# A change to a kernel

A Trainium2 kernel in raw Bass. Each change is traced through the code before it is run; then its result is given, and at the end why.

## The inputs

From the reference program:

~~~python
D_MODEL = 1024
BATCH = 1
SEQ = 256
DEPTH = 1
N_META = 16
EPS = 1e-6
MLA_HEADS = 8
Q_LORA = 384
KV_LORA = 256
QK_NOPE = 64
QK_ROPE = 32
V_DIM = 64
ROPE_BASE = 10000.0
Q_BLOCK = 128
LRU_WIDTH = D_MODEL
LRU_BLOCKS = 8
LRU_BW = LRU_WIDTH // LRU_BLOCKS
CONV_WIDTH = 4
LRU_C = 8.0
N_EXPERTS = 32
TOP_K = 4
D_FF = D_MODEL
SWIGLU_ALPHA = 1.702
SWIGLU_LIMIT = 7.0
EXPERT_BLOCK = 128
OFF_CQ = 0
OFF_CKV = OFF_CQ + Q_LORA
OFF_KR = OFF_CKV + KV_LORA
OFF_RX = OFF_KR + QK_ROPE
OFF_RG = OFF_RX + LRU_WIDTH
OFF_GATE = OFF_RG + LRU_WIDTH
D_IN = OFF_GATE + 2 * D_MODEL
kernel_name = 'hybrid_mla_rglru_moe_meta'
_drawn_inputs = setup_inputs
def setup_inputs(seed: int = 0) -> dict:
    key = jax.random.key(seed)
    ks = jax.random.split(key, 32)
    f32 = jnp.float32
    def nrm(k, shape, scale):
        return jax.random.normal(k, shape, f32) * scale
    def gain(k, shape):
        return 1.0 + 0.01 * jax.random.normal(k, shape, f32)
    L = DEPTH
    a0 = jax.random.uniform(ks[13], (L, LRU_WIDTH), f32, 0.9, 0.999)
    return {
        'x': nrm(ks[0], (BATCH, SEQ, D_MODEL), 1.0),
        'meta_tokens': nrm(ks[1], (N_META, D_MODEL), 1.0),
        'norm_mix_g': gain(ks[2], (L, D_MODEL)),
        'w_in': nrm(ks[3], (L, D_MODEL, D_IN), D_MODEL ** -0.5),
        'b_gate': nrm(ks[4], (L, 2 * D_MODEL), 0.02),
        'q_norm_g': gain(ks[5], (L, Q_LORA)),
        'w_uq': nrm(ks[6], (L, Q_LORA, MLA_HEADS * (QK_NOPE + QK_ROPE)), Q_LORA ** -0.5),
        'kv_norm_g': gain(ks[7], (L, KV_LORA)),
        'w_ukv': nrm(ks[8], (L, KV_LORA, MLA_HEADS * (QK_NOPE + V_DIM)), KV_LORA ** -0.5),
        'w_ao': nrm(ks[9], (L, MLA_HEADS * V_DIM, D_MODEL), (MLA_HEADS * V_DIM) ** -0.5),
        'conv_w': nrm(ks[10], (L, CONV_WIDTH, LRU_WIDTH), CONV_WIDTH ** -0.5),
        'conv_b': nrm(ks[11], (L, LRU_WIDTH), 0.02),
        'w_rg_a': nrm(ks[12], (L, LRU_BLOCKS, LRU_BW, LRU_BW), LRU_BW ** -0.5),
        'b_rg_a': nrm(ks[14], (L, LRU_WIDTH), 0.02),
        'w_rg_x': nrm(ks[15], (L, LRU_BLOCKS, LRU_BW, LRU_BW), LRU_BW ** -0.5),
        'b_rg_x': nrm(ks[16], (L, LRU_WIDTH), 0.02),
        'rg_lambda': jnp.log(a0) - jnp.log1p(-a0),
        'w_ro': nrm(ks[17], (L, LRU_WIDTH, D_MODEL), LRU_WIDTH ** -0.5),
        'w_out': nrm(ks[18], (L, D_MODEL, D_MODEL), D_MODEL ** -0.5),
        'norm_ffn_g': gain(ks[19], (L, D_MODEL)),
        'w_router': nrm(ks[20], (L, D_MODEL, N_EXPERTS), D_MODEL ** -0.5),
        'b_router': nrm(ks[21], (L, N_EXPERTS), 0.01),
        'w_up': nrm(ks[22], (L, N_EXPERTS, D_MODEL, 2 * D_FF), D_MODEL ** -0.5),
        'b_up': nrm(ks[23], (L, N_EXPERTS, 2 * D_FF), 0.02),
        'w_down': nrm(ks[24], (L, N_EXPERTS, D_FF, D_MODEL), D_FF ** -0.5),
        'b_down': nrm(ks[25], (L, N_EXPERTS, D_MODEL), 0.02),
        'norm_final_g': gain(ks[26], (D_MODEL,)),
    }
def setup_inputs(seed=0):
    import zlib
    import numpy as np
    out = dict(_drawn_inputs(seed))
    spreads = {}
    factors = {'b_gate': 3.245,
     'q_norm_g': 4.503,
     'kv_norm_g': 3.686,
     'b_rg_a': 33.802,
     'b_rg_x': 13.977,
     'b_up': 5.218,
     'b_down': 20.99,
     'norm_final_g': 176.431,
     'conv_b': 3.084,
     'norm_ffn_g': 3.097,
     'b_router': 4.33}
    for name, (base, spread) in spreads.items():
        noise = np.random.default_rng([zlib.crc32(name.encode()), seed]).standard_normal(out[name].shape)
        drawn = base * np.exp(spread * noise) if base else spread * noise
        out[name] = __import__('jax').numpy.asarray(drawn.astype(out[name].dtype))
    for name, factor in factors.items():
        out[name] = (out[name] * factor).astype(out[name].dtype)
    return out
~~~

## The kernel

This version passes the check below. Parts that the changes do not touch are left out, as marked.

~~~python
import math
from contextlib import ExitStack
import numpy as np
import concourse.bass as bass
from concourse import mybir
F32 = mybir.dt.float32
I32 = mybir.dt.int32
ALU = mybir.AluOpType
ACT = mybir.ActivationFunctionType
AX_X = mybir.AxisListType.X
P = 128
D = 1024
N_META = 16
SEQ = 256
T = SEQ + N_META
# ... lines 16 to 18 left out
NOPE, ROPE, VD = 64, 32, 64
QD = NOPE + ROPE
# ... lines 21 to 23 left out
E = 32
TOP_K = 4
F = 1024
# ... lines 27 to 33 left out
KT = D // P
QT = Q_LORA // P
KVT = KV_LORA // P
TT = SEQ // P
# ... lines 38 to 42 left out
CAP = 64
BLOCKS = SEQ // CAP
UNROLL = 4
GROUPS = E // UNROLL
PER_EXPERT = 12
NCOL = E * BLOCKS + UNROLL
# ... lines 49 to 56 left out
CA = {}
_n = 0
for _name, _w in (("ident", 128), ("ones", 128), ("mask", 272), ("rot", 32), ("cos", T), ("sin", T)):
# ... lines 60 to 62 left out
CB = {}
_n = 0
for _name, _w in (("upper", 128), ("slot_id", 128), ("pick", NCOL), ("block_base", NCOL)):
    CB[_name] = (_n, _n + _w)
    _n += _w
NCB = _n
def constants():
    a = np.zeros((P, NCA), np.float32)
    a[:, slice(*CA["ident"])] = np.eye(P, dtype=np.float32)
    a[:, slice(*CA["ones"])] = 1.0
    q, k = np.arange(P)[:, None], np.arange(P)[None, :]
    a[:, CA["mask"][0] + 144:CA["mask"][1]] = np.where(k <= q, 0.0, MASKED)
    half = ROPE // 2
    rot = np.zeros((ROPE, ROPE), np.float32)
# ... lines 77 to 79 left out
    a[NOPE:QD, slice(*CA["rot"])] = rot
    inv = (np.float32(ROPE_BASE) ** (-np.arange(0, ROPE, 2, dtype=np.float32) / np.float32(ROPE))).astype(np.float32)
    ang = np.arange(T, dtype=np.float32)[:, None] * inv[None, :]
    a[NOPE:QD, slice(*CA["cos"])] = np.tile(np.cos(ang).astype(np.float32).T, (2, 1))
    a[NOPE:QD, slice(*CA["sin"])] = np.tile(np.sin(ang).astype(np.float32).T, (2, 1))
    b = np.zeros((P, NCB), np.float32)
# ... lines 86 to 92 stand in the diff
    loads = [("in", 0, 256), ("in", 256, 256), ("in", 512, 160), ("in", OFF_RX, 256), ("in", OFF_RG, 256),
             ("uq", 0, 384), ("uq", 384, 384), ("ukv", 0, 1024), ("gates", 0, 2)]
    for p in range(1, 4):
        loads += [("in", OFF_RX + 256 * p, 256), ("in", OFF_RG + 256 * p, 256), ("gates", 2 * p, 2)]
    for p in range(5):
# ... lines 98 to 105 left out
def layer(nc, x_in, meta_in, vec_in, ca_in, cb_in, w_in, w_uq, w_ukv, w_ao, w_rg_a, w_rg_x, w_ro, w_out,
          norm_ffn_g, w_router, b_router, w_up, b_up, w_down, b_down, norm_final_g, out):
    with ExitStack() as ctx:
        def sb(name, shape, dt=F32):
            return ctx.enter_context(nc.sbuf_tensor(name, shape, dt))
        def sem(name):
            return ctx.enter_context(nc.semaphore(name))
        ring = sb("ring", [P, SLOTS, SLOT])
        X = sb("X", [P, TT, D])
# ... lines 115 to 119 left out
        ps = ctx.enter_context(nc.psum_tensor("ps", [P, 8, 512], F32))
        at = [0]
        def view(n, start=None):
            a = at[0] if start is None else start
            if start is None:
                at[0] += n
            assert a + n <= WORK, (a, n)
            return work[:, a:a + n]
        xnT = view(KT * T).rearrange("p (k t) -> p k t", k=KT)
        qh = view(HEADS * SEQ).rearrange("p (h t) -> p h t", h=HEADS)
# ... lines 130 to 132 left out
        cq = view(QT * SEQ).rearrange("p (k t) -> p k t", k=QT)
        ckv_at = at[0]
        ckv = view(KVT * T).rearrange("p (k t) -> p k t", k=KVT)
        oT = view(4 * SEQ).rearrange("p (k t) -> p k t", k=4)
# ... lines 137 to 143 left out
        xg = view(2 * SEQ).rearrange("p (k t) -> p k t", k=2)
        ug = view(2 * SEQ).rearrange("p (k t) -> p k t", k=2)
        gel_at = at[0]
        gel = view(KT * SEQ).rearrange("p (k t) -> p k t", k=KT)
        PT = view(2 * 384, cq_at).rearrange("p (b k q) -> p b k q", b=2, k=3)
        S = view(2 * T, ckv_at).rearrange("p (b t) -> p b t", b=2)
        xs = view(3 * D, rg_at).rearrange("p (k d) -> p k d", k=3)
        metab = view(D, rg_at + 3 * D)
        sqq = view(QT * SEQ, rg_at + 4 * D - 768).rearrange("p (k t) -> p k t", k=QT)
        sqk = view(KVT * T, cq_at + 1312).rearrange("p (k t) -> p k t", k=KVT)
        rq = view(SEQ, rg_at + 1100)
        rk = view(T, rg_at + 1100 + SEQ)
        ropeu = view(2 * SEQ, gel_at + 6 * SEQ).rearrange("p (k t) -> p k t", k=2)
        q_at = KT * T
        vec_rows = view(P, q_at)[0:NVEC, :]
        mT = view(KT * SEQ, rg_at).rearrange("p (k t) -> p k t", k=KT)
        ta = view(4 * SEQ, rg_at + 2 * (T + 3) + 10 * T).rearrange("p (k t) -> p k t", k=4)
        at[0] = 0
        xn2 = view(TT * D).rearrange("p (i d) -> p i d", i=TT)
        gfin = view(D)
        posm = view(TT * NCOL).rearrange("p (i n) -> p i n", i=TT)
        gate = view(TT * NCOL).rearrange("p (i n) -> p i n", i=TT)
        lg = view(TT * E).rearrange("p (i e) -> p i e", i=TT)
        selm = view(TT * E).rearrange("p (i e) -> p i e", i=TT)
        tmp = view(6 * E).rearrange("p (k e) -> p k e", k=6)
        assert at[0] <= q_at + HEADS * SEQ
        at[0] = q_at + HEADS * SEQ
        gffn = view(D)
# ... lines 172 to 186 stand in the diff
        act_h = view(512)
        actT = view(512).rearrange("p (j t) -> p j t", j=4)
        y = view(512)
        assert at[0] <= gel_at
        hT_at = gel_at
        hT = view(KT * SEQ, hT_at).rearrange("p (i k t) -> p i k t", i=TT, k=KT)
        sqx = xn2
        sqf = view(TT * D, hT_at).rearrange("p (i d) -> p i d", i=TT)
        flag_i = sb("flag_i", [1, 1], I32)
        ident = ca[:, slice(*CA["ident"])]
        ones = ca[:, slice(*CA["ones"])]
        maskc = ca[:, slice(*CA["mask"])]
        rotm = ca[NOPE:QD, slice(*CA["rot"])]
        cosT = ca[NOPE:QD, slice(*CA["cos"])]
        sinT = ca[NOPE:QD, slice(*CA["sin"])]
        upper = cb[:, slice(*CB["upper"])]
        slot_id = cb[:, slice(*CB["slot_id"])]
        pick_e = cb[:, slice(*CB["pick"])]
        block_base = cb[:, slice(*CB["block_base"])]
# ... lines 206 to 234 left out
        cmax = col(2)
# ... lines 236 to 238 left out
        slot_loaded = [sem(f"slot_loaded{s}") for s in range(SLOTS)]
        weights_used = sem("weights_used")
        const_in, ident_in, vec_in_s, x_in0, x_in1 = (
            sem(n) for n in ("const_in", "ident_in", "vec_in_s", "x_in0", "x_in1"))
        meta_in_s, moe_in, bdn_in, gfin_in = (
            sem(n) for n in ("meta_in_s", "moe_in", "bdn_in", "gfin_in"))
        dve_chain = sem("dve_chain")
        vecT_done, vec_read, vec_ready, softplus_in, sp_exp = (
            sem(n) for n in ("vecT_done", "vec_read", "vec_ready", "softplus_in", "sp_exp"))
        hc_ready, ssx_set, x0_sumsq, x0_var, x0_std = (
            sem(n) for n in ("hc_ready", "ssx_set", "x0_sumsq", "x0_var", "x0_std"))
        x0s_ready, x_sumsq, x_var, x_std, rsx_ready = (
            sem(n) for n in ("x0s_ready", "x_sumsq", "x_var", "x_std", "rsx_ready"))
        x1s_ready, ms_ready, xT_done, xT_read, xT_read_dve = (
            sem(n) for n in ("x1s_ready", "ms_ready", "xT_done", "xT_read", "xT_read_dve"))
        xs_read = sem("xs_read")
        proj_done, proj_read, lora_sq, lora_sum, lora_var = (
            sem(n) for n in ("proj_done", "proj_read", "lora_sq", "lora_sum", "lora_var"))
        lora_std, lora_ready, krot_done, qrot_done, rope_ready = (
            sem(n) for n in ("lora_std", "lora_ready", "krot_done", "qrot_done", "rope_ready"))
        scores_done, scores_read, rowmax_ready, exp_done, probs_ready = (
            sem(n) for n in ("scores_done", "scores_read", "rowmax_ready", "exp_done", "probs_ready"))
        probsT_done, probsT_ready, attn_done, attn_ready = (
            sem(n) for n in ("probsT_done", "probsT_ready", "attn_done", "attn_ready"))
        conv_ready, gelu_arg, gelu_tanh, gelu_free, lru_tanh = (
            sem(n) for n in ("conv_ready", "gelu_arg", "gelu_tanh", "gelu_free", "lru_tanh"))
        lru_arg, lru_sqrt, recurrence_done = (
            sem(n) for n in ("lru_arg", "lru_sqrt", "recurrence_done"))
        branch_done, branch_read, out_done, h_half, h_sumsq = (
            sem(n) for n in ("branch_done", "branch_read", "out_done", "h_half", "h_sumsq"))
        h_var, h_std, xn2_ready = (
            sem(n) for n in ("h_var", "h_std", "xn2_ready"))
        wr_ready, hT_done, hT_ready, hT_ready2, logits_done = (
            sem(n) for n in ("wr_ready", "hT_done", "hT_ready", "hT_ready2", "logits_done"))
        mask_ready, gexp_done, pos_done, pos_done_read, gate_ready = (
# ... lines 274 to 281 stand in the diff
            sem(n) for n in ("lin_ready", "act_ready", "actT_done", "actT_ready", "y_ready"))
        scat_done, scat_added = (
            sem(n) for n in ("scat_done", "scat_added"))
        last_scat, last_added, f_sumsq, f_var, f_std = (
            sem(n) for n in ("last_scat", "last_added", "f_sumsq", "f_var", "f_std"))
        fin_ready, out_stored = (
            sem(n) for n in ("fin_ready", "out_stored"))
# ... lines 289 to 304 left out
        hosts = hosts[2:] + [("gr", i) for i in range(KT)]
# ... lines 306 to 312 left out
        def _(spe):
            for k in range(3):
                src = x_in[0, P * k:P * k + P, :] if k < 2 else meta_in[:, :]
                if k < 2:
                    spe.dma_start(X[:, k, :], src).then_inc((x_in0, x_in1)[k], 16)
# ... lines 318 to 320 left out
            for n, (kind, a, w) in enumerate(LOADS):
# ... lines 322 to 324 left out
                if kind == "in":
                    parts = [(KT * w, kview[:, :, a:a + w], KT)]
                elif kind == "ro":
                    parts = [(KT * w, w_ro[0].rearrange("(k p) n -> p k n", p=P)[:, :, a:a + w], KT)]
# ... lines 329 to 344 left out
            def expert_loads(it, i):
                for u in range(UNROLL):
                    for c in range(PER_EXPERT):
                        m = u * PER_EXPERT + c
                        s = (M0 + m) % SLOTS
                        spe.wait_ge(weights_used, it * (UNROLL * PER_EXPERT) + (M0 + m - SLOTS + 1))
                        if c < KT:
                            src = w_up[0, i * UNROLL + u, P * c:P * c + P, :]
                            dst = ring[:, s, :]
                        else:
                            r = 2 * P * (c - KT)
                            src = w_down[0, i * UNROLL + u, r:r + 2 * P, :].rearrange("(k p) n -> p k n", p=P)
                            dst = ring[:, s, :].rearrange("p (k n) -> p k n", k=2)
                        spe.dma_start(dst, src).then_inc(slot_loaded[s], 16)
            with spe.Fori(0, GROUPS) as it:
                expert_loads(it, it)
# ... lines 361 to 366 left out
            for i in range(TT):
                spe.wait_ge(fin_ready, i + 1)
                spe.dma_start(out[0, P * i:P * i + P, :], X[:, i, :]).then_inc(out_stored, 16)
            spe.wait_ge(out_stored, 16 * TT)
        @block.gpsimd
        def _(pool):
            pool.wait_ge(attn_ready, NU)
            pool.dma_start(gffn, norm_ffn_g[0:1, :].broadcast_to([P, D])).then_inc(moe_in, 16)
# ... lines 375 to 381 stand in the diff
            pool.wait_ge(h_half, 2 * TT)
            pool.dma_start(gfin, norm_final_g.rearrange("(a d) -> a d", a=1).broadcast_to([P, D])).then_inc(gfin_in, 16)
        @block.tensor
        def _(pe):
# ... lines 386 to 410 left out
            def project(job, c, width, lo, hi, part=0, last=False):
# ... lines 412 to 414 left out
                wv = ring[:, slot_of(n), 0:KT * w].rearrange("p (k n) -> p k n", k=KT)
                for k in range(KT):
                    ins = nc.tensor.matmul(ps[part:part + width, b, 0:hi - lo], wv[:, k, o:o + width],
                                           xnT[:, k, lo:hi], start=(k == 0), stop=(k == KT - 1))
# ... lines 419 to 425 left out
            nc.tensor.transpose(ps[:, 7, 0:NVEC], vec_rows, ident[0:NVEC, 0:NVEC]).then_inc(vecT_done, 1)
            for t in range(3):
                pe.wait_ge((x0s_ready, x1s_ready, ms_ready)[t], 1)
                for i in range(KT):
                    c = slice(P * i, P * i + P)
                    if t == 0 and i == 7:
                        pe.wait_ge(vec_read, 1)
                    if t < 2:
                        nc.tensor.transpose(ps[:, i, N_META + P * t:N_META + P * t + P], xs[:, t, c], ident)
                    else:
                        nc.tensor.transpose(ps[:, i, 0:N_META], xs[0:N_META, 2, c], ident[0:N_META, 0:N_META])\
                          .then_inc(xT_done, 1)
            pe.wait_ge(xT_read, KT // 2)
            pe.wait_ge(xT_read_dve, KT // 2)
# ... lines 440 to 448 left out
            for k in range(QT):
                ins = nc.tensor.matmul(ps[:, 4, 0:SEQ], ones, sqq[:, k, :], start=(k == 0), stop=(k == QT - 1))
# ... lines 451 to 586 left out
            for g in range(2):
# ... lines 588 to 593 left out
                for i in range(4):
                    b = branch_begin()
                    for k in range(4):
                        ins = nc.tensor.matmul(ps[:, b, 0:SEQ], wv[:, k, P * i:P * i + P], oT[:, k, :],
# ... lines 598 to 602 left out
            def turn_h(i):
                for k in range(KT):
                    if k % 4 == 0:
                        pe.wait_ge(h_half, 2 * i + k // 4 + 1)
                    ins = nc.tensor.transpose(ps[:, 4 + 2 * i + k // 4, P * (k % 4):P * (k % 4) + P],
                                              X[:, i, P * k:P * k + P], ident)
                    if k % 4 == 3:
                        ins.then_inc(hT_done, 1)
            def router(i):
                pe.wait_ge(hT_ready, i + 1)
                for k in range(KT):
                    if k == 4:
                        pe.wait_ge(hT_ready2, i + 1)
                    ins = nc.tensor.matmul(ps[:, i, 0:E], hT[:, i, k, :], wr[:, k, :], start=(k == 0), stop=(k == KT - 1))
# ... lines 617 to 641 left out
            router(0)
            turn_h(1)
            router(1)
            pe.wait_ge(mask_ready, 1)
            nc.tensor.matmul(ps[:, 2, 0:E], upper, selm[:, 0, :], start=True, stop=True)
# ... lines 647 to 668 stand in the diff
                    ins = nc.tensor.matmul(ps[:, 6 + c, :], gpickT[CAP * c:CAP * c + CAP, (u + 1) % 2, i, :],
                                           y[CAP * c:CAP * c + CAP, :], start=True, stop=True)
# ... lines 671 to 686 stand in the diff
                    n = it * UNROLL + u
                    w0 = u * PER_EXPERT
                    def loaded(m):
                        s = (M0 + m) % SLOTS
# ... lines 691 to 728 stand in the diff
                        for k in range(2):
                            f = 2 * t + k
                            g, j = f // 4, f % 4
                            for c in range(2):
                                ins = nc.tensor.matmul(ps[CAP * c:CAP * c + CAP, 5, :], actT[:, j, CAP * g:CAP * g + CAP],
# ... lines 734 to 737 left out
            with pe.Fori(0, GROUPS) as it:
                experts(it)
            with pe.If(over > 0):
                with pe.Fori(1, BLOCKS) as j:
                    with pe.Fori(0, GROUPS) as i:
                        experts(j * GROUPS + i)
                pe.wait_ge(y_ready, BLOCKS * E + 1)
                pe.wait_ge(scat_added, TT * BLOCKS * E + 1)
            pe.wait_ge(y_ready, E + 1)
            pe.wait_ge(scat_added, TT * E + 1)
            for i in range(TT):
                for c in range(2):
                    nc.tensor.matmul(ps[:, (6 if i == 0 else 0) + c, :], gpickT[CAP * c:CAP * c + CAP, 1, i, :],
                                     y[CAP * c:CAP * c + CAP, :], start=True, stop=True).then_inc(last_scat, 1)
        @block.scalar
        def _(act):
            act.dma_start(vec_rows, vec_in[:, :]).then_inc(vec_in_s, 16)
            act.dma_start(ca[:, 0:P], ca_in[:, 0:P]).then_inc(ident_in, 16)
            act.dma_start(ca[:, P:], ca_in[:, P:]).then_inc(const_in, 16)
            act.wait_ge(ssx_set, 1)
            nc.scalar.activation(dummy, dummy, ACT.Sqrt)
            act.wait_ge(x_in0, 16)
            nc.scalar.activation(xs[:, 0, :], X[:, 0, :], ACT.Square, accum_out=ssx[:, 0:1]).then_inc(x0_sumsq, 1)
# ... lines 761 to 763 left out
            nc.scalar.activation(xs[:, 1, :], X[:, 1, :], ACT.Square, accum_out=ssx[:, 1:2]).then_inc(x_sumsq, 1)
# ... lines 765 to 772 left out
            nc.scalar.activation(xs[0:N_META, 2, :], metab[0:N_META, :], ACT.Copy, scale=rsx[0:N_META, 2:3])\
              .then_inc(ms_ready, 1)
            act.wait_ge(vec_ready, 1)
            for i in range(0, KT, 2):
                act.wait_ge(xT_done, i + 1)
                nc.scalar.activation(xnT[:, i, :], ps[:, i, 0:T], ACT.Copy, scale=v("norm_mix_g", i)).then_inc(xT_read, 1)
            act.wait_ge(softplus_in, 1)
            nc.scalar.activation(sp[:, 0:8], sp[:, 0:8], ACT.Exp, scale=-1.0).then_inc(sp_exp, 1)
            def read(job):
# ... lines 782 to 785 left out
                if kind == "cq":
                    ins = nc.scalar.activation(cq[:, i, :], ps[:, b, 0:SEQ], ACT.Copy)
                elif kind == "ckv":
                    ins = nc.scalar.activation(ckv[:, i, :], ps[:, b, 0:T], ACT.Copy)
                elif kind == "kr":
                    ins = nc.scalar.activation(kh[NOPE:QD, 0, :], ps[NOPE:QD, b, 0:T], ACT.Copy)
                elif kind == "rx":
# ... lines 793 to 796 left out
                    ins = nc.scalar.activation(rxp[:, i % 2, CONV - 1:], ps[:, b, 0:T], ACT.Copy)
                elif kind == "q":
                    ins = nc.scalar.activation(qh[0:QD, i, :], ps[0:QD, b, 0:SEQ], ACT.Copy)
                elif kind == "k":
                    nc.scalar.activation(kh[0:NOPE, 2 * i, :], ps[0:NOPE, b, 0:T], ACT.Copy)
                    ins = nc.scalar.activation(kh[0:NOPE, 2 * i + 1, :], ps[NOPE:P, b, 0:T], ACT.Copy)
                elif kind == "v":
                    m = min(P, T - P * i)
                    ins = nc.scalar.activation(vtok[0:m, i, :], ps[0:m, b, :], ACT.Copy)
                elif kind == "rg":
                    if i >= 2:
                        act.wait_ge(gelu_free, i // 2)
                    nc.scalar.activation(ug[:, i % 2, :], ps[:, b, 0:SEQ], ACT.Square)
                    ins = nc.scalar.activation(xg[:, i % 2, :], ps[:, b, 0:SEQ], ACT.Copy)
# ... lines 811 to 826 left out
            def attention_read(s):
                if 1 <= s <= NU:
# ... lines 829 to 832 left out
                    nc.scalar.activation(PT[:, r % 2, 0:full, :],
                                         ps[:, 6, 0:P * full].rearrange("p (k q) -> p k q", k=full), ACT.Copy)
                    t, m = kts[-1]
                    nc.scalar.activation(PT[0:m, r % 2, t, :], ps[0:m, 6, P * t:P * t + P], ACT.Copy)\
                      .then_inc(probsT_ready, 1)
                if s >= 2:
# ... lines 839 to 842 left out
                    nc.scalar.activation(oT[o:o + VD, h // 2, P * b:P * b + P], ps[o:o + VD, 6, 3 * P:4 * P], ACT.Copy)\
# ... lines 844 to 886 left out
            for i in range(TT):
                act.wait_ge(h_half, 2 * i + 2)
                if i == 0:
                    nc.scalar.activation(sqx[:, i, :], X[:, i, :], ACT.Square, accum_out=ss2[:, i:i + 1])\
                      .then_inc(h_sumsq, 1)
                act.wait_ge(hT_done, 2 * i + 1)
                nc.scalar.activation(hT[:, i, 0:4, :], ps[:, 4 + 2 * i, :].rearrange("p (k t) -> p k t", k=4),
                                     ACT.Copy).then_inc(hT_ready, 1)
                if i == 1:
                    nc.scalar.activation(sqx[:, i, :], X[:, i, :], ACT.Square, accum_out=ss2[:, i:i + 1])\
                      .then_inc(h_sumsq, 1)
                act.wait_ge(h_var, i + 1)
                nc.scalar.activation(rs2[:, i:i + 1], ss2[:, i:i + 1], ACT.Sqrt).then_inc(h_std, 1)
# ... lines 900 to 927 stand in the diff
                experts(it)
            act.wait_ge(flag_ready, 1)
            over = act.value_load(flag_i[0:1, 0:1], min_val=0, max_val=1)
            with act.If(over > 0):
# ... lines 932 to 935 left out
            for i in range(TT):
                for c in range(2):
                    act.wait_ge(last_added, 2 * i + c + 1)
                    nc.scalar.activation(sqf[:, i, 512 * c:512 * c + 512], X[:, i, 512 * c:512 * c + 512], ACT.Square,
# ... lines 940 to 943 left out
        def _(dve):
# ... lines 945 to 953 left out
            V.tensor_scalar(ssx[:, 0:1], ssx[:, 0:1], 1.0 / D, EPS, ALU.mult, ALU.add).then_inc(x0_var, 1)
# ... lines 955 to 958 left out
            V.tensor_scalar(xs[:, 0, :], X[:, 0, :], rsx[:, 0:1], None, ALU.mult).then_inc(x0s_ready, 1)
            dve.wait_ge(x_sumsq, 1)
            V.tensor_scalar(ssx[:, 1:2], ssx[:, 1:2], 1.0 / D, EPS, ALU.mult, ALU.add).then_inc(x_var, 1)
            dve.wait_ge(x_std, 1)
            link(V.reciprocal(rsx[:, 1:2], rsx[:, 1:2]))
            V.tensor_scalar(xs[:, 1, :], X[:, 1, :], rsx[:, 1:2], None, ALU.mult).then_inc(x1s_ready, 1)
            dve.wait_ge(x_sumsq, 2)
            V.tensor_scalar(ssx[:, 2:3], ssx[:, 2:3], 1.0 / D, EPS, ALU.mult, ALU.add).then_inc(x_var, 1)
# ... lines 967 to 973 left out
            for i in range(1, KT, 2):
# ... lines 975 to 979 left out
            link(V.tensor_scalar(sp[:, 16:24], sp[:, 0:8], 2.0, None, ALU.add))
# ... lines 981 to 983 left out
            link(V.tensor_scalar(sp[:, 24:32], sp[:, 0:8], 1.0 / 17, 1.0 / 15, ALU.mult, ALU.add))
            for d in (13, 11, 9, 7, 5, 3, 1):
                link(V.tensor_tensor(sp[:, 24:32], sp[:, 24:32], sp[:, 0:8], ALU.mult))
                link(V.tensor_scalar(sp[:, 24:32], sp[:, 24:32], 1.0 / d, None, ALU.add))
            link(V.tensor_tensor(sp[:, 24:32], sp[:, 24:32], sp[:, 16:24], ALU.mult))
            link(V.tensor_scalar(sp[:, 8:16], sp[:, 8:16], 0.0, None, ALU.max))
            link(V.scalar_tensor_tensor(out=sp[:, 24:32], in0=sp[:, 24:32], scalar=2.0, in1=sp[:, 8:16],
                                        op0=ALU.mult, op1=ALU.add))
# ... lines 992 to 994 left out
            dve.wait_ge(xT_done, KT)
# ... lines 996 to 1016 left out
            V.tensor_scalar(rq, ps[:, 4, 0:SEQ], 1.0 / Q_LORA, EPS, ALU.mult, ALU.add).then_inc(lora_var, 1)
            V.tensor_scalar(rk, ps[:, 5, 0:T], 1.0 / KV_LORA, EPS, ALU.mult, ALU.add).then_inc(lora_var, 1)
# ... lines 1019 to 1056 left out
            def gelu_end(p):
                dve.wait_ge(gelu_tanh, p + 1)
                V.scalar_tensor_tensor(out=gel[:, 2 * p:2 * p + 2, :], in0=ug, scalar=1.0, in1=xg,
                                       op0=ALU.add, op1=ALU.mult).then_inc(gelu_free, 1)
            def recur_arg(p):
# ... lines 1062 to 1064 left out
                V.scalar_tensor_tensor(out=th, in0=tr, scalar=1.0, in1=th, op0=ALU.add, op1=ALU.mult).then_inc(lru_arg, 1)
            def recur(p):
# ... lines 1067 to 1069 left out
                V.tensor_tensor_scan(tr[:, 0, :], av[:, 0, :], ti[:, 0, :], 0.0, ALU.mult, ALU.add)
                link(V.tensor_tensor_scan(tr[:, 1, :], av[:, 1, :], ti[:, 1, :], 0.0, ALU.mult, ALU.add))
# ... lines 1072 to 1074 left out
            def softmax_in(s):
# ... lines 1076 to 1081 left out
                ins = V.scalar_tensor_tensor(out=S[:, k, 0:w], in0=ps[:, 4 + k, 0:w], scalar=SCALE,
                                             in1=maskc[:, T - w:T], op0=ALU.mult, op1=ALU.add)
                ins.then_inc(scores_read, 1)
                dve.wait_ge(scores_read, s + 1)
                link(V.tensor_reduce(mx[:, k:k + 1], S[:, k, 0:w], AX_X, ALU.max))
# ... lines 1087 to 1098 left out
            def merge_rec(i):
                dve.wait_ge(proj_read, JOB[("gr", i)] + 1)
                dve.wait_ge(branch_done, i + 1)
                V.scalar_tensor_tensor(out=mT[:, i, :], in0=ta[:, i % 4, :], scalar=1.0, in1=ps[:, (3, 7)[i % 2], 0:SEQ],
                                       op0=ALU.add, op1=ALU.mult).then_inc(branch_read, 1)
            def merge_attn(i):
                dve.wait_ge(proj_read, JOB[("ga", i)] + 1)
                dve.wait_ge(branch_done, KT + i + 1)
                link(V.scalar_tensor_tensor(out=ta[:, i % 4, :], in0=ta[:, i % 4, :], scalar=1.0,
                                            in1=ps[:, (3, 7)[i % 2], 0:SEQ], op0=ALU.add, op1=ALU.mult))
                V.tensor_tensor(mT[:, i, :], mT[:, i, :], ta[:, i % 4, :], ALU.add).then_inc(branch_read, 1)
# ... lines 1110 to 1128 left out
                if kind == "gr" and i % 2 == 1 and i > 1:
                    merge_rec(i - 3)
                    merge_rec(i - 2)
            merge_rec(KT - 2)
            merge_rec(KT - 1)
# ... lines 1134 to 1147 stand in the diff
                dve.wait_ge(logits_done, i + 1)
                link(V.scalar_tensor_tensor(out=lg[:, i, :], in0=ps[:, i, 0:E], scalar=rs2[:, i:i + 1], in1=brt,
                                            op0=ALU.mult, op1=ALU.add))
                return V.max(t8[:, i, :], lg[:, i, :])
            def normed(i):
                V.scalar_tensor_tensor(out=xn2[:, i, :], in0=X[:, i, :], scalar=rs2[:, i:i + 1], in1=gffn,
                                       op0=ALU.mult, op1=ALU.mult).then_inc(xn2_ready, 1)
            for i in range(TT):
# ... lines 1156 to 1158 left out
                    dve.wait_ge(weights_used, M0)
                for c in range(2):
                    xi = X[:, i, 512 * c:512 * c + 512]
                    ins = V.scalar_tensor_tensor(out=xi, in0=ps[:, 2 * i + c, :], scalar=0.5, in1=xi,
                                                 op0=ALU.mult, op1=ALU.add)
# ... lines 1164 to 1170 stand in the diff
                    dve.wait_ge(h_sumsq, i + 1)
                    V.tensor_scalar(ss2[:, i:i + 1], ss2[:, i:i + 1], 1.0 / D, EPS, ALU.mult, ALU.add).then_inc(h_var, 1)
                dve.wait_ge(hT_done, 2 * i + 2)
                V.tensor_copy(hT[:, i, 4:8, :], ps[:, 5 + 2 * i, :].rearrange("p (k t) -> p k t", k=4))\
                 .then_inc(hT_ready2, 1)
                if i == 1:
                    logits(0)
                    dve.wait_ge(h_sumsq, i + 1)
                    V.tensor_scalar(ss2[:, i:i + 1], ss2[:, i:i + 1], 1.0 / D, EPS, ALU.mult, ALU.add).then_inc(h_var, 1)
# ... lines 1180 to 1186 left out
            k4 = t8[:, :, TOP_K - 1:TOP_K].broadcast_to([P, TT, E])
            gt, eq, rank = (tmp[:, 2 * q:2 * q + 2, :] for q in range(3))
            V.tensor_tensor(eq, lg, k4, ALU.is_equal)
            link(V.tensor_tensor(gt, lg, k4, ALU.is_gt))
            link(V.tensor_reduce(ngt, gt, AX_X, ALU.add))
            for i in range(TT):
                ins = V.tensor_tensor_scan(rank[:, i, :], ones[:, 0:E], eq[:, i, :], ngt[:, i:i + 1], ALU.mult, ALU.add)
            link(ins)
            link(V.scalar_tensor_tensor(out=eq, in0=rank, scalar=TOP_K + 0.5, in1=eq, op0=ALU.is_lt, op1=ALU.mult))
            V.tensor_tensor(selm, gt, eq, ALU.add).then_inc(mask_ready, 1)
            normed(1)
            dve.wait_ge(mask_ready, 1)
            dve.wait_ge(pos_done, 1)
            link(V.scalar_tensor_tensor(out=rank, in0=ps[:, 2, 0:TT * E].rearrange("p (i e) -> p i e", i=TT), scalar=1.0,
                                        in1=selm, op0=ALU.add, op1=ALU.mult))
            for j in range(BLOCKS + 1):
                w = min(E, NCOL - E * j)
                bb = block_base[:, E * j:E * j + w].rearrange("p (a n) -> p a n", a=1).broadcast_to([P, TT, w])
                ins = V.scalar_tensor_tensor(out=posm[:, :, E * j:E * j + w], in0=rank[:, :, 0:w], scalar=-1.0,
                                             in1=bb, op0=ALU.add, op1=ALU.subtract)
                if j == 0:
                    link(ins)
                    pick_tokens(0)
            dve.wait_ge(gexp_done, TT)
            link(V.tensor_tensor(lg, lg, selm, ALU.mult))
            link(V.tensor_reduce(esum, lg, AX_X, ALU.add))
            link(V.reciprocal(esum, esum))
            for i in range(TT):
                for j in range(BLOCKS + 1):
                    w = min(E, NCOL - E * j)
                    ins = V.tensor_scalar(gate[:, i, E * j:E * j + w], lg[:, i, 0:w], esum[:, i:i + 1], None, ALU.mult)
            ins.then_inc(gate_ready, 1)
# ... lines 1219 to 1253 stand in the diff
            over = dve.value_load(flag_i[0:1, 0:1], min_val=0, max_val=1)
            with dve.If(over > 0):
                with dve.Fori(1, BLOCKS) as j:
                    with dve.Fori(0, GROUPS) as i:
                        experts(j * GROUPS + i)
            def add_last(i, c):
                dve.wait_ge(last_scat, 2 * i + c + 1)
                xi = X[:, i, 512 * c:512 * c + 512]
                V.tensor_tensor(xi, ps[:, (6 if i == 0 else 0) + c, :], xi, ALU.add).then_inc(last_added, 1)
            def final_var(i):
                dve.wait_ge(f_sumsq, 2 * i + 2)
                link(V.tensor_tensor(ssf[:, i:i + 1], ssh[:, 2 * i:2 * i + 1], ssh[:, 2 * i + 1:2 * i + 2], ALU.add))
                V.tensor_scalar(ssf[:, i:i + 1], ssf[:, i:i + 1], 1.0 / D, EPS, ALU.mult, ALU.add).then_inc(f_var, 1)
            def final_norm(i):
                dve.wait_ge(f_std, i + 1)
                link(V.reciprocal(rsf[:, i:i + 1], rsf[:, i:i + 1]))
                V.scalar_tensor_tensor(out=X[:, i, :], in0=X[:, i, :], scalar=rsf[:, i:i + 1], in1=gfin,
# ... lines 1271 to 1280 left out
_INS = ["x", "meta_tokens", "vec", "ca", "cb", "w_in", "w_uq", "w_ukv", "w_ao", "w_rg_a", "w_rg_x", "w_ro", "w_out",
        "norm_ffn_g", "w_router", "b_router", "w_up", "b_up", "w_down", "b_down", "norm_final_g"]
def kernel(**inputs):
    import concourse.bacc as _bacc
    from concourse.bass_utils import run_bass_kernel_spmd as _run
    arrays = {k: np.ascontiguousarray(np.asarray(a)) for k, a in inputs.items()}
    arrays["vec"] = np.concatenate([arrays[name].reshape(rows, P) for name, rows in VEC_ROWS], axis=0)
# ... lines 1288 to 1294 left out
    args.append(nc.dram_tensor("out_0_dram", (1, SEQ, D), F32, kind="ExternalOutput").ap())
# ... lines 1296 to 1298 left out
~~~

## The check

Each version is built for the chip and then run in the instruction-level simulator with its race detector on. The run must end, and the outputs must be finite and agree with the reference within bounds. A version can fail by a data race, a semaphore race, a deadlock, NaN or inf, wrong values, a read of memory that it has not written, or a refusal by the build. The simulator fills memory that was never written with NaN and refuses most reads of bytes that still belong to an earlier tile. The race detector takes semaphore waits and drains, with what follows from them, as order. Queue order serves between TensorE's matmuls and transposes, except in the row-tile case below; on another engine it does not order a compute instruction's write after an earlier compute instruction's read, whatever the distance. It also counts as data races, when nothing orders them, two engines on one PSUM bank and 32-partition quadrant, reads included; two matmuls from different row tiles of one tiling mode into one bank and quadrant; and two Pool instructions in which different Q7 cores both read or both write the same 16 partitions, the cores being counted from each operand's start partition. A wait on an engine's compute instruction covers its earlier compute instructions. Most reads of SBUF or PSUM bytes last written under another tensor's name are refused, padding included.

## Change 1, to the kernel above

~~~diff
--- before.py
+++ after.py
@@ -86,7 +86,7 @@
     b[:, slice(*CB["upper"])] = np.triu(np.ones((P, P), np.float32), 1)
     b[:, slice(*CB["slot_id"])] = np.arange(P) % CAP
     n = np.arange(NCOL)
-    b[:E, slice(*CB["pick"])] = (n[None, :] % E == np.arange(E)[:, None])
+    b[:2 * E, slice(*CB["pick"])] = (n[None, :] % E == np.arange(2 * E)[:, None] % E)
     b[:, slice(*CB["block_base"])] = CAP * (n // E)
     return a, b
 def mixer_loads():
@@ -172,15 +172,14 @@
         wr = view(KT * E).rearrange("p (k e) -> p k e", k=KT)
         brt = view(E)
         cb = view(NCB)
-        bup = view(2 * F)
+        bup = view(F)
+        xeT = view(2 * KT * P).rearrange("p (b k t) -> p b k t", b=2, k=KT)
         assert at[0] <= ckv_at + KVT * T
         at[0] = ckv_at + KVT * T
         sel = view(2 * CAP).rearrange("p (b t) -> p b t", b=2)
-        pick = view(TT * CAP).rearrange("p (i t) -> p i t", i=TT)
+        pick = view(TT * P).rearrange("p (i u t) -> p i u t", i=TT, u=2)
         gpick = view(TT * P).rearrange("p (i t) -> p i t", i=TT)
         gpickT = view(2 * TT * P).rearrange("p (b i t) -> p b i t", b=2, i=TT)
-        xe = view(512)
-        xeT = view(512).rearrange("p (j t) -> p j t", j=4)
         hg = view(512)
         hl = view(512)
         sg = view(512)
@@ -274,8 +273,8 @@
             sem(n) for n in ("mask_ready", "gexp_done", "pos_done", "pos_done_read", "gate_ready"))
         gateT_done, flag_ready, pick_ready, route_ready = (
             sem(n) for n in ("gateT_done", "flag_ready", "pick_ready", "route_ready"))
-        y_zeroed, gather_done, xe_ready, xeT_done, xeT_ready = (
-            sem(n) for n in ("y_zeroed", "gather_done", "xe_ready", "xeT_done", "xeT_ready"))
+        y_zeroed, gather_done, xeT_ready = (
+            sem(n) for n in ("y_zeroed", "gather_done", "xeT_ready"))
         gpickT_done, gpickT_ready, hidden_read, glu_ready, sig_done = (
             sem(n) for n in ("gpickT_done", "gpickT_ready", "hidden_read", "glu_ready", "sig_done"))
         lin_ready, act_ready, actT_done, actT_ready, y_ready = (
@@ -375,7 +374,8 @@
             pool.dma_start(wr, w_router[0].rearrange("(k p) e -> p k e", p=P)).then_inc(moe_in, 16)
             pool.dma_start(brt, b_router[0:1, :].broadcast_to([P, E])).then_inc(moe_in, 16)
             pool.dma_start(cb, cb_in[:, :]).then_inc(moe_in, 16)
-            pool.dma_start(bup[0:E, :], b_up[0]).then_inc(moe_in, 16)
+            for b in range(2):
+                pool.dma_start(bup[E * b:E * b + E, :], b_up[0, :, F * b:F * b + F]).then_inc(moe_in, 16)
             pool.wait_ge(y_zeroed, 1)
             for c in range(2):
                 pool.dma_start(y[CAP * c:CAP * c + E, :], b_down[0, :, 512 * c:512 * c + 512]).then_inc(bdn_in, 16)
@@ -647,22 +647,23 @@
             nc.tensor.matmul(ps[:, 2, E:2 * E], ones, selm[:, 0, :], start=True, stop=False, skip_group_check=True)
             nc.tensor.matmul(ps[:, 2, E:2 * E], upper, selm[:, 1, :], start=False, stop=True, skip_group_check=True)\
               .then_inc(pos_done, 1)
-            nc.tensor.matmul(ps[:, 3, 0:E], ones, selm[:, 0, :], start=True, stop=False)
-            nc.tensor.matmul(ps[:, 3, 0:E], ones, selm[:, 1, :], start=False, stop=True).then_inc(pos_done, 1)
-            def gather():
-                for c in range(2):
+            nc.tensor.matmul(ps[:, 1, 64:64 + E], ones, selm[:, 0, :], start=True, stop=False)
+            nc.tensor.matmul(ps[:, 1, 64:64 + E], ones, selm[:, 1, :], start=False, stop=True).then_inc(pos_done, 1)
+            def gather(h):
+                for j in range(4):
                     for i in range(TT):
-                        ins = nc.tensor.matmul(ps[CAP * c:CAP * c + CAP, 2, :], pick[:, i, :],
-                                               xn2[:, i, 512 * c:512 * c + 512], start=(i == 0), stop=(i == TT - 1))
+                        ins = nc.tensor.matmul(ps[:, 2 + h, P * j:P * j + P], xn2[:, i, P * (4 * h + j):P * (4 * h + j) + P],
+                                               pick[:, i, :, :], start=(i == 0), stop=(i == TT - 1))
                 ins.then_inc(gather_done, 1)
-            def turn_route():
+            def turn_route(bank, o):
                 for i in range(TT):
-                    ins = nc.tensor.transpose(ps[:, 5, P * i:P * i + P], gpick[:, i, :], ident)
+                    ins = nc.tensor.transpose(ps[:, bank, o + P * i:o + P * i + P], gpick[:, i, :], ident)
                 ins.then_inc(gpickT_done, 1)
-            def turn_gathered():
-                for j in range(4):
-                    ins = nc.tensor.transpose(ps[:, 3, P * j:P * j + P], xe[:, P * j:P * j + P], ident)
-                ins.then_inc(xeT_done, 1)
+            def up_bias(par):
+                for q in range(4):
+                    c, b = q % 2, q // 2
+                    nc.tensor.matmul(ps[CAP * c:CAP * c + CAP, b, :], sel[E * b:E * b + E, par, :],
+                                     bup[E * b:E * b + E, 512 * c:512 * c + 512], start=True, stop=False)
             def scatter(u, i, it):
                 pe.wait_ge(scat_added, (it * UNROLL + u) * TT + (i + 1))
                 for c in range(2):
@@ -671,16 +672,16 @@
                 ins.then_inc(scat_done, 1)
             pe.wait_ge(xn2_ready, TT)
             pe.wait_ge(pick_ready, 1)
-            gather()
+            gather(0)
+            gather(1)
             pe.wait_ge(gate_ready, 1)
             for i in range(TT):
                 ins = nc.tensor.transpose(ps[:, 4, P * i:P * i + P], gate[:, i, 0:P], ident)
             ins.then_inc(gateT_done, 1)
-            pe.wait_ge(xe_ready, 1)
+            pe.wait_ge(route_ready, 1)
+            turn_route(4, SEQ)
             pe.wait_ge(pos_done_read, 1)
-            turn_gathered()
-            pe.wait_ge(route_ready, 1)
-            turn_route()
+            up_bias(0)
             pe.wait_ge(bdn_in, 32)
             def experts(it):
                 for u in range(UNROLL):
@@ -691,38 +692,33 @@
                         before = sum(32 if LOADS[q][0] == "gates" else 16 for q in range(s, M0, SLOTS))
                         pe.wait_ge(slot_loaded[s], it * (16 * UNROLL * PER_EXPERT // SLOTS) + (before + 16 * (m // SLOTS + 1)))
                         return s
-                    pe.wait_ge(hidden_read, n + 1)
-                    for q in range(4):
-                        c, b = q % 2, q // 2
-                        nc.tensor.matmul(ps[CAP * c:CAP * c + CAP, b, :], sel[0:E, u % 2, :],
-                                         bup[0:E, 512 * q:512 * q + 512], start=True, stop=False)
-                    pe.wait_ge(xeT_ready, n + 1)
                     for k in range(KT):
+                        if u % 2 == 0 and k % 4 == 0:
+                            pe.wait_ge(xeT_ready, n + (k // 4 + 1))
                         s = loaded(w0 + k)
-                        g, j = k // 4, k % 4
                         for q in range(4):
                             c, b = q % 2, q // 2
-                            ins = nc.tensor.matmul(ps[CAP * c:CAP * c + CAP, b, :], xeT[:, j, CAP * g:CAP * g + CAP],
+                            ins = nc.tensor.matmul(ps[CAP * c:CAP * c + CAP, b, :], xeT[:, u // 2, k, CAP * (u % 2):CAP * (u % 2) + CAP],
                                                    ring[:, s, 512 * q:512 * q + 512], start=False, stop=(k == KT - 1))
                         ins.then_inc(weights_used, 1)
                         if k == 1:
                             pe.wait_ge(y_ready, n + 1)
                             scatter(u, 0, it)
-                        if k == 4:
-                            scatter(u, 1, it)
+                    if u % 2 == 0:
+                        pe.wait_ge(pick_ready, it * (UNROLL // 2) + (u // 2 + 2))
+                    pe.wait_ge(gpickT_ready, n + 1)
+                    gather(u % 2)
                     pe.wait_ge(route_ready, n + 2)
-                    pe.wait_ge(xe_ready, n + 1)
-                    gather()
-                    pe.wait_ge(gpickT_ready, n + 1)
-                    turn_route()
+                    pe.wait_ge(hidden_read, n + 1)
+                    up_bias((u + 1) % 2)
                     pe.wait_ge(act_ready, n + 1)
                     for j in range(4):
                         ins = nc.tensor.transpose(ps[:, 4, P * j:P * j + P], act_h[:, P * j:P * j + P], ident)
                     ins.then_inc(actT_done, 1)
-                    pe.wait_ge(xe_ready, n + 2)
-                    turn_gathered()
+                    scatter(u, 1, it)
+                    pe.wait_ge(xeT_ready, n + 2)
+                    turn_route(3 - u % 2, 0)
                     pe.wait_ge(actT_ready, n + 1)
-                    pe.wait_ge(gpickT_ready, n + 2)
                     for t in range(4):
                         s = loaded(w0 + KT + t)
                         wv = ring[:, s, :].rearrange("p (k n) -> p k n", k=2)
@@ -900,28 +896,32 @@
             act.wait_ge(mask_ready, 1)
             for i in range(TT):
                 nc.scalar.activation(lg[:, i, :], lg[:, i, :], ACT.Exp, bias=nm1[:, i:i + 1]).then_inc(gexp_done, 1)
-            act.wait_ge(gather_done, 1)
-            nc.scalar.activation(xe, ps[:, 2, :], ACT.Copy).then_inc(xe_ready, 1)
+            for h in range(2):
+                act.wait_ge(gather_done, h + 1)
+                nc.scalar.activation(xeT[:, 0, 4 * h:4 * h + 4, :], ps[:, 2 + h, :].rearrange("p (j t) -> p j t", j=4),
+                                     ACT.Copy).then_inc(xeT_ready, 1)
             act.wait_ge(gateT_done, 1)
             nc.scalar.activation(gpickT[:, 1, :, :], ps[:, 4, 0:SEQ].rearrange("p (i t) -> p i t", i=TT),
                                  ACT.Copy).then_inc(y_ready, 1)
             act.wait_ge(gpickT_done, 1)
-            nc.scalar.activation(gpickT[:, 0, :, :], ps[:, 5, 0:SEQ].rearrange("p (i t) -> p i t", i=TT),
+            nc.scalar.activation(gpickT[:, 0, :, :], ps[:, 4, SEQ:2 * SEQ].rearrange("p (i t) -> p i t", i=TT),
                                  ACT.Copy).then_inc(gpickT_ready, 1)
             def experts(it):
                 for u in range(UNROLL):
                     n = it * UNROLL + u
+                    h = u % 2
                     act.wait_ge(glu_ready, n + 1)
                     nc.scalar.activation(sg, hg, ACT.Sigmoid, scale=ALPHA).then_inc(sig_done, 1)
-                    act.wait_ge(gather_done, n + 2)
-                    act.wait_ge(xeT_done, n + 1)
-                    nc.scalar.activation(xe, ps[:, 2, :], ACT.Copy).then_inc(xe_ready, 1)
-                    act.wait_ge(gpickT_done, n + 2)
-                    nc.scalar.activation(gpickT[:, (u + 1) % 2, :, :], ps[:, 5, 0:SEQ].rearrange("p (i t) -> p i t", i=TT),
-                                         ACT.Copy).then_inc(gpickT_ready, 1)
+                    act.wait_ge(gather_done, n + 3)
+                    nc.scalar.activation(xeT[:, 1 - u // 2, 4 * h:4 * h + 4, :],
+                                         ps[:, 2 + h, :].rearrange("p (j t) -> p j t", j=4), ACT.Copy).then_inc(xeT_ready, 1)
                     act.wait_ge(actT_done, n + 1)
                     nc.scalar.activation(actT, ps[:, 4, :].rearrange("p (j t) -> p j t", j=4), ACT.Copy)\
                       .then_inc(actT_ready, 1)
+                    act.wait_ge(gpickT_done, n + 2)
+                    nc.scalar.activation(gpickT[:, (u + 1) % 2, :, :],
+                                         ps[:, 3 - h, 0:SEQ].rearrange("p (i t) -> p i t", i=TT),
+                                         ACT.Copy).then_inc(gpickT_ready, 1)
                     act.wait_ge(weights_used, n * PER_EXPERT + (M0 + PER_EXPERT))
                     nc.scalar.activation(y, ps[:, 5, :], ACT.Copy).then_inc(y_ready, 1)
             with act.Fori(0, GROUPS) as it:
@@ -1134,14 +1134,14 @@
             for i in range(KT):
                 merge_attn(i)
             def pick_tokens(n):
-                for i in range(TT):
-                    ins = V.tensor_scalar(pick[:, i, :], slot_id[:, 0:CAP], posm[:, i, bass.ds(n, 1)], None, ALU.is_equal)
-                ins.then_inc(pick_ready, 1)
+                at_slot = slot_id.rearrange("p (i u t) -> p i u t", i=1, u=2).broadcast_to([P, TT, 2, CAP])
+                wanted = posm[:, :, bass.ds(n, 2)].rearrange("p i (u t) -> p i u t", t=1).broadcast_to([P, TT, 2, CAP])
+                V.tensor_tensor(pick, at_slot, wanted, ALU.is_equal).then_inc(pick_ready, 1)
             def route(n, par):
                 for i in range(TT):
                     V.tensor_scalar(gpick[:, i, :], slot_id, posm[:, i, bass.ds(n, 1)], gate[:, i, bass.ds(n, 1)],
                                     ALU.is_equal, ALU.mult)
-                V.tensor_scalar(sel[0:E, par, :], ones[0:E, 0:CAP], pick_e[0:E, bass.ds(n, 1)], None, ALU.mult)\
+                V.tensor_scalar(sel[0:2 * E, par, :], ones[0:2 * E, 0:CAP], pick_e[0:2 * E, bass.ds(n, 1)], None, ALU.mult)\
                  .then_inc(route_ready, 1)
             t8 = top8.rearrange("p (i k) -> p i k", i=TT)
             def logits(i):
@@ -1164,7 +1164,7 @@
                     ins.then_inc(h_half, 1)
                 if i == 0:
                     V.memset(y, 0.0).then_inc(y_zeroed, 1)
-                    dve.wait_ge(moe_in, 16 * 5)
+                    dve.wait_ge(moe_in, 16 * 6)
                     g8 = vec[:, VEC_AT["norm_ffn_g"]:VEC_AT["norm_ffn_g"] + KT].rearrange("p (k a) -> p k a", a=1)
                     V.tensor_tensor(wr, wr, g8.broadcast_to([P, KT, E]), ALU.mult).then_inc(wr_ready, 1)
                 if i == 0:
@@ -1219,35 +1219,34 @@
             dve.wait_ge(gate_ready, 1)
             route(0, 0)
             dve.wait_ge(pos_done, 2)
-            V.tensor_reduce(cmax[:, 0:1], ps[:, 3, 0:E], AX_X, ALU.max).then_inc(pos_done_read, 1)
+            V.tensor_reduce(cmax[:, 0:1], ps[:, 1, 64:64 + E], AX_X, ALU.max).then_inc(pos_done_read, 1)
             dve.wait_ge(pos_done_read, 1)
             link(V.tensor_scalar(cmax[:, 1:2], cmax[:, 0:1], CAP + 0.5, None, ALU.is_gt))
             V.tensor_copy(flag_i[0:1, 0:1], cmax[0:1, 1:2]).then_inc(flag_ready, 1)
-            dve.sem_inc(hidden_read, 1)
             dve.sem_inc(scat_added, 1)
-            dve.wait_ge(xeT_done, 1)
-            V.tensor_copy(xeT, ps[:, 3, :].rearrange("p (j t) -> p j t", j=4)).then_inc(xeT_ready, 1)
+            def add_scattered(n, i):
+                dve.wait_ge(scat_done, n * TT + (i + 1))
+                xi = X[:, i, :].rearrange("p (c n) -> p c n", c=2)
+                V.tensor_tensor(xi, ps[:, 6:8, :], xi, ALU.add).then_inc(scat_added, 1)
             def experts(it):
                 for u in range(UNROLL):
                     n = it * UNROLL + u
+                    if u % 2 == 0:
+                        dve.wait_ge(gather_done, n + 2)
+                        pick_tokens(n + 2)
                     dve.wait_ge(gpickT_done, n + 1)
-                    pick_tokens(n + 1)
                     route(n + 1, (u + 1) % 2)
-                    for i in range(TT):
-                        dve.wait_ge(scat_done, n * TT + (i + 1))
-                        xi = X[:, i, :].rearrange("p (c n) -> p c n", c=2)
-                        V.tensor_tensor(xi, ps[:, 6:8, :], xi, ALU.add).then_inc(scat_added, 1)
+                    add_scattered(n, 0)
                     dve.wait_ge(weights_used, n * PER_EXPERT + (M0 + KT))
                     V.tensor_scalar(hg, ps[:, 0, :], LIMIT, None, ALU.min).then_inc(glu_ready, 1)
                     V.tensor_scalar(hl, ps[:, 1, :], LIMIT, -LIMIT, ALU.min, ALU.max).then_inc(hidden_read, 1)
-                    dve.wait_ge(hidden_read, n + 2)
+                    dve.wait_ge(hidden_read, n + 1)
                     V.scalar_tensor_tensor(out=hl, in0=hl, scalar=1.0, in1=hg, op0=ALU.add, op1=ALU.mult)\
                      .then_inc(lin_ready, 1)
                     dve.wait_ge(lin_ready, n + 1)
                     dve.wait_ge(sig_done, n + 1)
                     V.tensor_tensor(act_h, hl, sg, ALU.mult).then_inc(act_ready, 1)
-                    dve.wait_ge(xeT_done, n + 2)
-                    V.tensor_copy(xeT, ps[:, 3, :].rearrange("p (j t) -> p j t", j=4)).then_inc(xeT_ready, 1)
+                    add_scattered(n, 1)
             with dve.Fori(0, GROUPS) as it:
                 experts(it)
             dve.wait_ge(flag_ready, 1)
~~~

### Trace

1. Hunks in order.
- `constants`: `pick` one-hot repeated on partitions 32..63.
- Layout: `bup` shrinks to F, `xeT` becomes [2, 8, 128] (2048) before the assert, `pick` becomes [TT, 2, 64], old `xe`/`xeT` removed.
- Semaphores `xe_ready`, `xeT_done` removed.
- Pool: two `bup` DMAs, partitions 0..31 and 32..63; `moe_in` total 6 DMAs.
- PE: counts go to `ps[:, 1, 64:96]`; `gather(h)` writes bank 2+h already transposed; `turn_route(bank, o)`; new `up_bias(par)`.
- PE prologue: two gathers, `turn_route(4, SEQ)`, `up_bias(0)`.
- PE loop: waits reordered, bias moved to the previous trip, `scatter(u, 1)` moved, `turn_route(3 - u % 2, 0)`.
- ACT: `xeT` copies from banks 2/3, `gpickT` copies from bank 4 or 3-h.
- DVE: `pick_tokens` for two experts, `sel` on 64 partitions, wait 96, `add_scattered`, `hidden_read` preset removed.

2. Space and counts. The first region changes by -1024 + 2048 = +1024 floats. The base is `q_at + HEADS*SEQ` = 2176 + 2048 = 4224; old content is 1024 + 256 + 32 + NCB (128+128+132+132 = 520) + 2048 = 3880, ending at 8104; the new end is 9128. The bound `ckv_at + KVT * T` depends on lines 130 to 132, left out, so the sum cannot be closed. The second region shrinks by 1024 - 128. `moe_in`: gffn, wr, brt, cb and two `bup` loads give 96 = `16 * 6`, a full-count wait.

3. `up_bias`: do row tiles collide in a bank? For b = 0 both operands start at partition 0 and write bank 0; for b = 1 they start at 32 and write bank 1. The two row tiles use different banks within a call. Apart from the early meta-token transposes (K = 16), which PE's waits on `xT_read` and `xT_read_dve` cover, the earlier matmuls into those banks are K = 128, another tiling mode. Successive calls keep row tile b on bank b. Values: `bup[32b+e, 512c:]` is `b_up[e, 1024b + 512c:]`, the same columns as the old `512*q` with q = 2b + c. The c = 0 and c = 1 groups sit in quadrants 0-1 and 2-3, so each `start=True` clears only its own. The prologue call follows `pos_done_read >= 1`, after DVE read `ps[:, 1, 64:96]`, which also covers the earlier DVE logits reads of banks 0 and 1. In the loop `hidden_read >= n+1` is the `hl` read of bank 1, which covers the earlier `hg` read of bank 0. `route_ready >= n+2` orders the `sel` read.

4. Count matmuls into bank 1 against DVE `logits(1)` reading `ps[:, 1, 0:E]`: PE waits on `mask_ready`, incremented after `lg` was formed from both logits. Closed.

5. Prologue `gather(0)` into bank 2, where DVE read `ps[:, 2, 0:64]` for `rank`: `pick_ready >= 1` comes from a later DVE instruction, so it covers that read. Bank 3 holds out-projection data read by DVE long before. Groups j = 0..3 are sequential; each `start` clears bits of finished groups only.

6. Prologue bank 4. PE writes the gate transposes to `ps[:, 4, 0:256]` and increments `gateT_done`. ACT does `act.wait_ge(gateT_done, 1)` and reads `ps[:, 4, 0:SEQ]`, incrementing `y_ready`. PE next does only `pe.wait_ge(route_ready, 1)` and `turn_route(4, SEQ)`, writing `ps[:, 4, 256:512]` on all 128 partitions. Does anything order the ACT read before that write? `route_ready` 1 comes from `route(0, 0)` on DVE, preceded by `dve.wait_ge(gate_ready, 1)`; earlier DVE waits on ACT are `gexp_done`, incremented before the ACT read. PE first waits on `y_ready` inside the loop at k == 1, later. In the other direction ACT waits on `gpickT_done` only after its read. The old code put this transpose in bank 5. The Trainium skill, PSUM — Partial Sum Buffer, states that two engines on one bank and quadrant collide even at disjoint columns, so semaphores must guard by bank and not by address. The check counts this pair as a data race. No ordering exists on any schedule.

7. Loop deadlock check, n = 0. PE waits `xeT_ready` 1 and 2 (prologue copies), `y_ready` 1, `scat_added` 1 (preset). DVE waits `gather_done >= 2`, picks, `pick_ready` = 2, matching `0*2 + 0 + 2`. `gather(0)` makes `gather_done` 3; ACT waits n+3 = 3, `xeT_ready` 3. At n = 1: `gather(1)`, 4, `xeT_ready` 4. At n = 2 PE waits 3 and 4 on buffer 1, written at u = 0, 1 with `1 - u//2` = 1. `scatter(0, 1)` needs `scat_added >= 2`, given by `add_scattered(0, 0)`; n = 1, i = 0 needs 3, given by `add_scattered(0, 1)`. Last trip n = 31: `pick_tokens(32)` issued at n = 30 reads columns 32, 33; overflow end n = 126 reads 128, 129 < 132. No cycle appears.

8. Loop banks 2/3. At n = 0 `gather(0)` writes bank 2, `turn_route(3, 0)` bank 3 after `xeT_ready >= 2`, the prologue read of bank 3. At n = 1 `gather(1)` waits `gpickT_ready >= 2`, the ACT read of bank 3; `turn_route(2, 0)` waits `xeT_ready >= 3`, the read of bank 2. At n = 2 `gather(0)` waits `gpickT_ready >= 3`. These close. Bank 4 transposes at n = 0 follow `gpickT_ready >= 1`, covering both ACT prologue reads.

9. SBUF reuse. ACT overwrites `xeT` buffer `1 - u//2` after `gather_done >= n+3`, which follows the earlier up matmuls on PE. The `gpickT[(u+1)%2]` write follows `gpickT_done >= n+2`, issued after `scatter(u, 1)`, its last reader. `pick` is rewritten after `gather_done >= n+2`, both gathers of the previous pair. `gpick` rewrite waits `gpickT_done >= n+1`. The `y` write waits on the down matmuls, after `scatter(u, 1)`. With the wait `gpickT_ready >= n+2` removed, bank 5 is used only by down matmuls and the `y` read, ordered by `y_ready >= n+1`.

10. Weighing. The loop traces clean in counts and banks. The space assert of step 2 cannot be judged from the printed lines. The certain fault is step 6: the ACT read of `ps[:, 4, 0:SEQ]` and the PE write by `turn_route(4, SEQ)` share bank 4 and all quadrants with no semaphore between them. The forecast is a data race reported in the MoE prologue.

Verdict before the run: it fails with a data race (chance of passing: 6 in 100).

### Result

The version failed with a data race.

~~~text
PsumBankConflict: PSUM bank conflict (core 0): Activation READ(ps) and the earlier PE WRITE(ps) both use PSUM bank 4, partitions 0-31, and nothing orders them: the earlier instruction is PE instruction #682 and engine Activation is only synchronized with PE instructions through #680.
Prior Instruction I-1900 :  PE Matmult out=[dt.float32@ps_set+2432:[[4096, 128], [1, 128]]] in=[dt.float32@ca_set:[[1104, 128], [1, 128]], dt.float32@work_set+9760:[[16800, 128], [1, 128]]] start_tensor_calc=True stop_tensor_calc=True is_transpose=True tile_size=(128, 128) tile_position=(0, 0)  update:S[gpickT_done]++1
Current Instruction I-3196 : ACT Activation wait:S[gateT_done]>=1 out=[dt.float32@work_set+10144:[[16800, 128], [1, 256]]] in=[dt.float32@ps_set+2048:[[4096, 128], [1, 256]], 0, 1, 0] func=ActivationFunctionType.Copy  update:S[y_ready]++1
~~~

## Why change 1 failed

Another version passed the same check. Against the failing version:

~~~diff
--- before.py
+++ after.py
@@ -679,7 +679,7 @@
                 ins = nc.tensor.transpose(ps[:, 4, P * i:P * i + P], gate[:, i, 0:P], ident)
             ins.then_inc(gateT_done, 1)
             pe.wait_ge(route_ready, 1)
-            turn_route(4, SEQ)
+            turn_route(5, 0)
             pe.wait_ge(pos_done_read, 1)
             up_bias(0)
             pe.wait_ge(bdn_in, 32)
@@ -743,7 +743,7 @@
             pe.wait_ge(scat_added, TT * E + 1)
             for i in range(TT):
                 for c in range(2):
-                    nc.tensor.matmul(ps[:, (6 if i == 0 else 0) + c, :], gpickT[CAP * c:CAP * c + CAP, 1, i, :],
+                    nc.tensor.matmul(ps[:, (6 if i == 0 else 4) + c, :], gpickT[CAP * c:CAP * c + CAP, 1, i, :],
                                      y[CAP * c:CAP * c + CAP, :], start=True, stop=True).then_inc(last_scat, 1)
         @block.scalar
         def _(act):
@@ -904,7 +904,7 @@
             nc.scalar.activation(gpickT[:, 1, :, :], ps[:, 4, 0:SEQ].rearrange("p (i t) -> p i t", i=TT),
                                  ACT.Copy).then_inc(y_ready, 1)
             act.wait_ge(gpickT_done, 1)
-            nc.scalar.activation(gpickT[:, 0, :, :], ps[:, 4, SEQ:2 * SEQ].rearrange("p (i t) -> p i t", i=TT),
+            nc.scalar.activation(gpickT[:, 0, :, :], ps[:, 5, 0:SEQ].rearrange("p (i t) -> p i t", i=TT),
                                  ACT.Copy).then_inc(gpickT_ready, 1)
             def experts(it):
                 for u in range(UNROLL):
@@ -1258,7 +1258,7 @@
             def add_last(i, c):
                 dve.wait_ge(last_scat, 2 * i + c + 1)
                 xi = X[:, i, 512 * c:512 * c + 512]
-                V.tensor_tensor(xi, ps[:, (6 if i == 0 else 0) + c, :], xi, ALU.add).then_inc(last_added, 1)
+                V.tensor_tensor(xi, ps[:, (6 if i == 0 else 4) + c, :], xi, ALU.add).then_inc(last_added, 1)
             def final_var(i):
                 dve.wait_ge(f_sumsq, 2 * i + 2)
                 link(V.tensor_tensor(ssf[:, i:i + 1], ssh[:, 2 * i:2 * i + 1], ssh[:, 2 * i + 1:2 * i + 2], ALU.add))
~~~

The gate transposes write `ps[:, 4, 0:256]` and increment `gateT_done`. ACT waits only on `gateT_done` before it reads `ps[:, 4, 0:SEQ]`. That is I-3196: offset 2048 = 4·512, 256 columns.

PE meanwhile waits only on `route_ready` and runs `turn_route(4, SEQ)`. Its second transpose is I-1900: offset 2432 = 2048 + 256 + 128. `route_ready` comes from DVE's `route(0, 0)`, which does not depend on the ACT read. ACT waits on `gpickT_done` only after that read. ACT is therefore synchronized with PE through #680, while the write is #682.

The columns are disjoint, but the rule is per bank and quadrant. The message states it, and the Trainium skill, PSUM — Partial Sum Buffer, agrees.

The earlier kernel was protected because `turn_route` wrote bank 5. The repair restores that with `turn_route(5, 0)` and the matching ACT read of `ps[:, 5, 0:SEQ]`, a real cure. That read follows `gpickT_done`, and the first down matmul into bank 5 follows `pe.wait_ge(gpickT_ready, n + 1)`.

A chip would be harmed whenever the two accesses overlap in time: the same skill page reports `PSUM_COLLISION` and wrong data for the reader (not run on a chip here).

The trace in hindsight. Step 6 decided it, naming the same pair, bank and missing wait as the message. 

Step 2 rested on left-out lines for `HEADS` = 8 and for the bound `ckv_at + KVT * T`. The build passed that assert, and the message's offsets give the bound. `gpick[:, 1, :]` at 9760 puts `gpick` at 9632, `pick` at 9376 and `sel` at 9248, so 9128 fits under 9248. `gpickT[:, 1]` at 9888 + 256 = 10144 matches I-3196.

The loop checks of steps 7 to 9 agree with the simulator pass of the repaired version, whose expert loops are unchanged. The trace named no second fault. The repair also moves the last scatter for `i` = 1 from banks 0 and 1, where the last `up_bias` leaves groups with `stop=False`, to banks 4 and 5; the trace did not examine that scatter, the message does not concern it, and no run shown tells whether the old banks would have failed.

To carry over. When a TensorE output is moved into the free columns of a PSUM bank that another engine reads, look for a semaphore between that read and the new write. Disjoint columns in one bank and quadrant still collide.
